# Input projection re-cut so the narrow column chunk comes last of the QKV chunks, with start-up loads and branch-phase waits adjusted

A Trainium2 kernel in raw Bass, reviewed for correctness before it was run.

## The reference

~~~python
import jax, jax.numpy as jnp
from jax import lax
import numpy as np
D_MODEL = 1024
BATCH = 1
SEQ = 256
DEPTH = 2
HEAD_DIM = 64
ROPE_THETA = 10000.0
NORM_EPS = 1e-6
A_HEADS = 8
IDX_HEADS = 4
IDX_DIM = 64
IDX_TOPK_MAX = 256
B_HEADS = 8
B_KV_HEADS = 2
WINDOW = 128
C_HEADS = 8
MOBA_BLOCK = 256
MOBA_TOPK = 3
C_Q_CHUNK = 64
Q_BLOCK = 128
N_BRANCH = 3
BRANCH_WIDTH = 8 * HEAD_DIM
D_FF = 4 * D_MODEL
IN_SIZES = (
    A_HEADS * HEAD_DIM, HEAD_DIM, HEAD_DIM,
    IDX_HEADS * IDX_DIM, IDX_DIM, IDX_HEADS,
    B_HEADS * HEAD_DIM, B_KV_HEADS * HEAD_DIM, B_KV_HEADS * HEAD_DIM,
    C_HEADS * HEAD_DIM, C_HEADS * HEAD_DIM, C_HEADS * HEAD_DIM,
    N_BRANCH * D_MODEL,
)
N_IN = sum(IN_SIZES)
kernel_name = 'hybrid_dsa_swa_moba_gated_block'
def rms_norm(x, g):
    xf = x.astype(jnp.float32)
    y = xf * lax.rsqrt(jnp.mean(xf * xf, axis=-1, keepdims=True) + NORM_EPS)
    return (y * g.astype(jnp.float32)).astype(x.dtype)
def rope_tables(seq, dim):
    inv = 1.0 / (ROPE_THETA ** (jnp.arange(0, dim, 2, dtype=jnp.float32) / dim))
    ang = jnp.arange(seq, dtype=jnp.float32)[:, None] * inv[None, :]
    return jnp.cos(ang), jnp.sin(ang)
def apply_rope(x, cos, sin):
    half = x.shape[-1] // 2
    x1, x2 = x[..., :half], x[..., half:]
    c = cos[None, :, None, :].astype(x.dtype)
    s = sin[None, :, None, :].astype(x.dtype)
    return jnp.concatenate([x1 * c - x2 * s, x1 * s + x2 * c], axis=-1)
def dsa_attention(q, k, v, q_idx, k_idx, w_idx):
    b, s, h, d = q.shape
    top_k = min(IDX_TOPK_MAX, s // 4)
    key_pos = jnp.arange(s)
    idx_scale = (IDX_DIM ** -0.5) * (IDX_HEADS ** -0.5)
    att_scale = d ** -0.5
    def one_block(i):
        start = i * Q_BLOCK
        qb = lax.dynamic_slice_in_dim(q, start, Q_BLOCK, axis=1)
        qib = lax.dynamic_slice_in_dim(q_idx, start, Q_BLOCK, axis=1)
        wb = lax.dynamic_slice_in_dim(w_idx, start, Q_BLOCK, axis=1)
        qpos = start + jnp.arange(Q_BLOCK)
        dots = jnp.einsum('bqhe,bse->bqhs', qib, k_idx).astype(jnp.float32)
        score = jnp.einsum('bqh,bqhs->bqs', wb.astype(jnp.float32), jax.nn.relu(dots)) * idx_scale
        causal = key_pos[None, :] <= qpos[:, None]
        score = jnp.where(causal[None], score, -jnp.inf)
        _, sel = lax.top_k(score, top_k)
        valid = sel <= qpos[None, :, None]
        k_sel = jax.vmap(lambda kk, ii: kk[ii])(k, sel)
        v_sel = jax.vmap(lambda vv, ii: vv[ii])(v, sel)
        logits = jnp.einsum('bqhd,bqkd->bqhk', qb, k_sel).astype(jnp.float32) * att_scale
        logits = jnp.where(valid[:, :, None, :], logits, -jnp.inf)
        p = jax.nn.softmax(logits, axis=-1).astype(v.dtype)
        return jnp.einsum('bqhk,bqkd->bqhd', p, v_sel)
    out = lax.map(one_block, jnp.arange(s // Q_BLOCK))
    return out.transpose(1, 0, 2, 3, 4).reshape(b, s, h * d)
def swa_sink_attention(q, k, v, sinks):
    b, s, hq, d = q.shape
    hkv = k.shape[2]
    g = hq // hkv
    nq = s // WINDOW
    qb = q.reshape(b, nq, WINDOW, hkv, g, d)
    pad = ((0, 0), (WINDOW, 0), (0, 0), (0, 0))
    kp = jnp.pad(k, pad).reshape(b, nq + 1, WINDOW, hkv, d)
    vp = jnp.pad(v, pad).reshape(b, nq + 1, WINDOW, hkv, d)
    kb = jnp.concatenate([kp[:, :-1], kp[:, 1:]], axis=2)
    vb = jnp.concatenate([vp[:, :-1], vp[:, 1:]], axis=2)
    logits = jnp.einsum('bnqhgd,bnkhd->bnhgqk', qb, kb).astype(jnp.float32) * (d ** -0.5)
    qpos = jnp.arange(nq)[:, None] * WINDOW + jnp.arange(WINDOW)[None, :]
    kpos = jnp.arange(nq)[:, None] * WINDOW - WINDOW + jnp.arange(2 * WINDOW)[None, :]
    diff = qpos[:, :, None] - kpos[:, None, :]
    mask = (diff >= 0) & (diff < WINDOW) & (kpos[:, None, :] >= 0)
    logits = jnp.where(mask[None, :, None, None], logits, -jnp.inf)
    sink = sinks.astype(jnp.float32).reshape(hkv, g)[None, None, :, :, None, None]
    sink = jnp.broadcast_to(sink, logits.shape[:-1] + (1,))
    p = jax.nn.softmax(jnp.concatenate([logits, sink], axis=-1), axis=-1)[..., :-1]
    out = jnp.einsum('bnhgqk,bnkhd->bnqhgd', p.astype(v.dtype), vb)
    return out.reshape(b, s, hq * d)
def moba_attention(q, k, v):
    b, s, h, d = q.shape
    nkb = -(-s // MOBA_BLOCK)
    pad = nkb * MOBA_BLOCK - s
    padw = ((0, 0), (0, pad), (0, 0), (0, 0))
    kbl = jnp.pad(k, padw).reshape(b, nkb, MOBA_BLOCK, h, d).transpose(0, 3, 1, 2, 4)
    vbl = jnp.pad(v, padw).reshape(b, nkb, MOBA_BLOCK, h, d).transpose(0, 3, 1, 2, 4)
    kmean = jnp.mean(kbl.astype(jnp.float32), axis=3)
    n_sel = min(MOBA_TOPK, nkb - 1)
    scale = d ** -0.5
    bi = jnp.arange(b)[:, None, None, None]
    hi = jnp.arange(h)[None, :, None, None]
    blk_ids = jnp.arange(nkb)
    def one_chunk(c):
        start = c * C_Q_CHUNK
        qc = lax.dynamic_slice_in_dim(q, start, C_Q_CHUNK, axis=1).transpose(0, 2, 1, 3)
        qpos = start + jnp.arange(C_Q_CHUNK)
        own = start // MOBA_BLOCK
        k_own = lax.dynamic_index_in_dim(kbl, own, axis=2, keepdims=False)
        v_own = lax.dynamic_index_in_dim(vbl, own, axis=2, keepdims=False)
        kpos_own = own * MOBA_BLOCK + jnp.arange(MOBA_BLOCK)
        l_own = jnp.einsum('bhqd,bhkd->bhqk', qc, k_own).astype(jnp.float32) * scale
        l_own = jnp.where((kpos_own[None, :] <= qpos[:, None])[None, None], l_own, -jnp.inf)
        if n_sel == 0:
            p_own = jax.nn.softmax(l_own, axis=-1).astype(v.dtype)
            out = jnp.einsum('bhqk,bhkd->bhqd', p_own, v_own)
            return out.transpose(0, 2, 1, 3)
        gate = jnp.einsum('bhqd,bhnd->bhqn', qc.astype(jnp.float32), kmean)
        gate = jnp.where((blk_ids < own)[None, None, None, :], gate, -jnp.inf)
        _, sel = lax.top_k(gate, n_sel)
        valid = sel < own
        k_sel = kbl[bi, hi, sel]
        v_sel = vbl[bi, hi, sel]
        l_sel = jnp.einsum('bhqd,bhqnkd->bhqnk', qc, k_sel).astype(jnp.float32) * scale
        l_sel = jnp.where(valid[..., None], l_sel, -jnp.inf).reshape(b, h, C_Q_CHUNK, n_sel * MOBA_BLOCK)
        p = jax.nn.softmax(jnp.concatenate([l_sel, l_own], axis=-1), axis=-1).astype(v.dtype)
        p_sel = p[..., :n_sel * MOBA_BLOCK].reshape(b, h, C_Q_CHUNK, n_sel, MOBA_BLOCK)
        p_own = p[..., n_sel * MOBA_BLOCK:]
        out = (jnp.einsum('bhqnk,bhqnkd->bhqd', p_sel, v_sel)
               + jnp.einsum('bhqk,bhkd->bhqd', p_own, v_own))
        return out.transpose(0, 2, 1, 3)
    out = lax.map(one_chunk, jnp.arange(s // C_Q_CHUNK))
    return out.transpose(1, 0, 2, 3, 4).reshape(b, s, h * d)
def hybrid_layer(x, cos, sin, norm1, w_in, sinks, w_branch, w_out, norm2, w_ff1, w_ff2):
    b, s, _ = x.shape
    h = rms_norm(x, norm1)
    proj = h @ w_in
    split_points = np.cumsum(np.array(IN_SIZES))[:-1].tolist()
    (aq, ak, av, iq, ik, iw, bq, bk, bv, cq, ck, cv, gates) = jnp.split(proj, split_points, axis=-1)
    aq = apply_rope(aq.reshape(b, s, A_HEADS, HEAD_DIM), cos, sin)
    ak = apply_rope(ak[:, :, None, :], cos, sin)[:, :, 0, :]
    iq = apply_rope(iq.reshape(b, s, IDX_HEADS, IDX_DIM), cos, sin)
    ik = apply_rope(ik[:, :, None, :], cos, sin)[:, :, 0, :]
    o_a = dsa_attention(aq, ak, av, iq, ik, iw)
    bq = apply_rope(bq.reshape(b, s, B_HEADS, HEAD_DIM), cos, sin)
    bk = apply_rope(bk.reshape(b, s, B_KV_HEADS, HEAD_DIM), cos, sin)
    bv = bv.reshape(b, s, B_KV_HEADS, HEAD_DIM)
    o_b = swa_sink_attention(bq, bk, bv, sinks)
    cq = apply_rope(cq.reshape(b, s, C_HEADS, HEAD_DIM), cos, sin)
    ck = apply_rope(ck.reshape(b, s, C_HEADS, HEAD_DIM), cos, sin)
    cv = cv.reshape(b, s, C_HEADS, HEAD_DIM)
    o_c = moba_attention(cq, ck, cv)
    branches = jnp.stack([o_a, o_b, o_c], axis=2)
    g = jax.nn.sigmoid(gates.reshape(b, s, N_BRANCH, D_MODEL))
    merged = jnp.sum(g * jnp.einsum('bsnc,ncd->bsnd', branches, w_branch), axis=2)
    x = x + merged @ w_out
    h2 = rms_norm(x, norm2)
    x = x + jnp.square(jax.nn.relu(h2 @ w_ff1)) @ w_ff2
    return x
def setup_inputs(seed: int = 0) -> dict:
    key = jax.random.key(seed)
    ks = jax.random.split(key, 10)
    f32 = jnp.float32
    x = jax.random.normal(ks[0], (BATCH, SEQ, D_MODEL), f32)
    norm1 = 1.0 + 0.01 * jax.random.normal(ks[1], (DEPTH, D_MODEL), f32)
    w_in = jax.random.normal(ks[2], (DEPTH, D_MODEL, N_IN), f32) * D_MODEL ** -0.5
    sinks = 0.5 * jax.random.normal(ks[3], (DEPTH, B_HEADS), f32)
    w_branch = jax.random.normal(ks[4], (DEPTH, N_BRANCH, BRANCH_WIDTH, D_MODEL), f32) * BRANCH_WIDTH ** -0.5
    w_out = jax.random.normal(ks[5], (DEPTH, D_MODEL, D_MODEL), f32) * D_MODEL ** -0.5
    norm2 = 1.0 + 0.01 * jax.random.normal(ks[6], (DEPTH, D_MODEL), f32)
    w_ff1 = jax.random.normal(ks[7], (DEPTH, D_MODEL, D_FF), f32) * D_MODEL ** -0.5
    w_ff2 = jax.random.normal(ks[8], (DEPTH, D_FF, D_MODEL), f32) * D_FF ** -0.5
    norm_f = 1.0 + 0.01 * jax.random.normal(ks[9], (D_MODEL,), f32)
    return {'x': x, 'norm1': norm1, 'w_in': w_in, 'sinks': sinks, 'w_branch': w_branch,
            'w_out': w_out, 'norm2': norm2, 'w_ff1': w_ff1, 'w_ff2': w_ff2, 'norm_f': norm_f}
def reference(x, norm1, w_in, sinks, w_branch, w_out, norm2, w_ff1, w_ff2, norm_f):
    cos, sin = rope_tables(x.shape[1], HEAD_DIM)
    for l in range(DEPTH):
        x = hybrid_layer(x, cos, sin, norm1[l], w_in[l], sinks[l], w_branch[l], w_out[l],
                         norm2[l], w_ff1[l], w_ff2[l])
    return rms_norm(x, norm_f)
_drawn_inputs = setup_inputs
def setup_inputs(seed=0):
    import zlib
    import numpy as np
    out = dict(_drawn_inputs(seed))
    spreads = {}
    factors = {'norm1': 3.817, 'sinks': 6.477, 'norm2': 4.346, 'norm_f': 5.637}
    for name, (base, spread) in spreads.items():
        noise = np.random.default_rng([zlib.crc32(name.encode()), seed]).standard_normal(out[name].shape)
        drawn = base * np.exp(spread * noise) if base else spread * noise
        out[name] = __import__('jax').numpy.asarray(drawn.astype(out[name].dtype))
    for name, factor in factors.items():
        out[name] = (out[name] * factor).astype(out[name].dtype)
    return out
~~~

## The kernel before

This version passed the check below.

Parts that the change does not touch are left out, as marked.

~~~python
from contextlib import ExitStack
import concourse.bass as bass
from concourse import mybir
F32 = mybir.dt.float32
F32R = mybir.dt.float32r
BF16 = mybir.dt.bfloat16
ALU = mybir.AluOpType
ACT = mybir.ActivationFunctionType
AX = mybir.AxisListType
P = 128
SEQ = 256
MT = SEQ // P
D = 1024
KT = D // P
HD = 64
DFF = 4096
LAYERS = 2
EPS = 1e-6
QKV = 3268
GATES = 3 * D
N_IN = QKV + GATES
CW = 512
KU = 4
SHORT = QKV % CW
CHUNKS = 1 + N_IN // CW
QKV_CHUNKS = 1 + QKV // CW
RING = 4
RAW = 2
FFC = DFF // CW
K_STRAIGHT = 10
K_GATES = 2 * QKV_CHUNKS
K_BRANCH = K_GATES + 2 * (GATES // CW)
K_OUT = K_BRANCH + 6
K_UP0 = K_OUT + 4
K_UP1 = K_UP0 + 2
K_LOOP = K_UP1 + RING
MLP_ROUNDS = (FFC - 2) // 2
K_DOWN7 = K_UP1 + RING * (FFC - 1)
UNITS = K_DOWN7 + 2
assert UNITS % RING == 0 and FFC % 2 == 0 and K_DOWN7 == K_LOOP + 2 * RING * MLP_ROUNDS
A_Q, A_K, A_V = 0, 512, 576
I_Q, I_K, I_W = 640, 896, 960
B_Q, B_K, B_V = 964, 1476, 1604
C_Q, C_K, C_V = 1732, 2244, 2756
SCALE = HD ** -0.5
IDX_SCALE = (64 ** -0.5) * (4 ** -0.5)
TOPK = SEQ // 4
ROUNDS = TOPK // 8
TAKEN = -3.0e38
MASKED = -1.0e30
STEPS = [("i", 0), ("i", 1)] + [(b, p) for b in "bca" for p in range(4)]
NS = len(STEPS)
Q_COL = {"a": A_Q, "i": I_Q, "b": B_Q, "c": C_Q}
BRANCHES = "bca"
BRANCH_INDEX = {"a": 0, "b": 1, "c": 2}
FIRST_A = STEPS.index(("a", 0))
def key_of(step):
# ... lines 58 to 62 left out
    if b == "b":
        return (B_K + HD * (p // 2), 1) if p % 2 == 0 else None
    return C_K + P * p, 2
KEY_JOB = {}
for _s in range(NS):
    KEY_JOB[_s] = (KEY_JOB[_s - 1] if _s else -1) + (key_of(_s) is not None)
T_JOBS = []
for _u in range(NS + 3):
    if _u < NS:
        T_JOBS.append(("q", _u))
        if key_of(_u):
            T_JOBS.append(("k", _u))
    if _u - 3 >= 2:
        T_JOBS.append(("o", _u - 3))
NT = len(T_JOBS)
NO = NS - 2
def value_col(branch, head):
    return {"a": A_V, "b": B_V + HD * (head // 4), "c": C_V + HD * head}[branch]
def program(nc, x, norm1, w_in, sinks, w_branch, w_out, norm2, w_ff1, w_ff2, norm_f, rope, masks,
            identity, out):
    win_v = w_in.rearrange("l (k p) n -> p (l k) n", p=P)
    wbr_v = w_branch.rearrange("l b (k p) n -> p (l b k) n", p=P)
    wout_v = w_out.rearrange("l (k p) n -> p (l k) n", p=P)
    wup_v = w_ff1.rearrange("l (k p) n -> p (l k) n", p=P)
    wdown_v = w_ff2.rearrange("l (k p) n -> p (l k) n", p=P)
    x_v = x.rearrange("b (m p) d -> p (b m) d", p=P)
    out_v = out.rearrange("b (m p) d -> p (b m) d", p=P)
    with ExitStack() as ctx:
        def sb(name, shape, dt=F32):
            return ctx.enter_context(nc.sbuf_tensor(name, shape, dt))
        def sem(name):
            return ctx.enter_context(nc.semaphore(name))
        bank = [ctx.enter_context(nc.psum_tensor(f"bank{i}", [P, 512], F32)) for i in range(8)]
# ... lines 96 to 194 left out
        wait_passed = sem("wait_passed")
        def proj_no(l, n):
            return l * (2 * CHUNKS) + (n + 1)
        def unit_no(l, k, it=None):
# ... lines 199 to 211 left out
        CONSTS = 4
        DVE_PER_LAYER = 1 + 2 * 4 + 1 + 4 * ROUNDS + 4 * NO + 4 + NO
        POOL_PER_LAYER = 2 * 3 + 5
        block = ctx.enter_context(nc.Block())
        @block.sync
        def _(sp):
            sp.sem_inc(lo_ready, RAW)
            sp.dma_start(xs[:, :, 0:CW], x_v[:, :, 0:CW]).then_inc(x_in[0], 16)
            def load(l, k, source, it=None, width=CW):
                sp.wait_ge(lo_ready, unit_no(l, k, it) + 1)
                sp.dma_start(raw[:, k % RAW, :, 0:width], source).then_inc(raw_in[k % RAW], 16)
            with sp.Fori(0, LAYERS) as l:
                sp.wait_ge(lo_ready, unit_no(l, 0) + 1)
                sp.dma_start(gain[:, 0, :], norm1[:, bass.ds(l * KT, KT)]).then_inc(small_in, 16)
                sp.dma_start(gain[:, 1, :], norm2[:, bass.ds(l * KT, KT)]).then_inc(small_in, 16)
                sp.dma_start(sink_raw[:, :], sinks[bass.ds(l, 1), :].to_broadcast([P, 8])).then_inc(small_in, 16)
                load(l, 0, win_v[:, bass.ds(l * KT, KU), 0:SHORT], width=SHORT)
                load(l, 1, win_v[:, bass.ds(l * KT + KU, KU), 0:SHORT], width=SHORT)
                with sp.Fori(0, (K_BRANCH - 2) // RING) as i:
                    for j in range(RING):
                        col = i * (2 * CW) + (SHORT + (j // 2) * CW)
                        load(l, 2 + j, win_v[:, bass.ds(l * KT + (j % 2) * KU, KU), bass.ds(col, CW)], it=i)
                for r in range(6):
                    c, b = r // 3, BRANCH_INDEX[BRANCHES[r % 3]]
                    load(l, K_BRANCH + r, wbr_v[:, bass.ds(l * 12 + b * KU, KU), c * CW:(c + 1) * CW])
                for r in range(4):
                    load(l, K_OUT + r, wout_v[:, bass.ds(l * KT + (r // 2) * KU, KU),
                                              (r % 2) * CW:(r % 2 + 1) * CW])
                for r in range(2):
                    load(l, K_UP0 + r, wup_v[:, bass.ds(l * KT + r * KU, KU), 0:CW])
                with sp.Fori(0, FFC - 1) as i:
                    for r in range(2):
                        load(l, K_UP1 + r, wup_v[:, bass.ds(l * KT + r * KU, KU), bass.ds((i + 1) * CW, CW)],
                             it=i)
                    for r in range(2):
                        load(l, K_UP1 + 2 + r, wdown_v[:, bass.ds(l * (DFF // P) + i * KU, KU),
                                                        r * CW:(r + 1) * CW], it=i)
                for r in range(2):
                    load(l, K_DOWN7 + r, wdown_v[:, bass.ds(l * (DFF // P) + (FFC - 1) * KU, KU),
                                                 r * CW:(r + 1) * CW])
            sp.wait_ge(act_t, 2 * FFC * LAYERS)
            sp.dma_start(gain_f, norm_f.rearrange("(o n) -> o n", o=1).to_broadcast([P, D])).then_inc(gf_in, 16)
            for c in range(2):
                sp.wait_ge(y_ready[0], c + 1)
                sp.dma_start(out_v[:, 0, c * CW:(c + 1) * CW],
                             normed[:, 0, c * CW:(c + 1) * CW]).then_inc(out_sent, 16)
            sp.wait_ge(out_sent, 16 * 2 * MT)
        @block.scalar
        def _(act):
            act.sem_inc(proj_ready, 1)
            act.dma_start(ident[:, :], identity).then_inc(ident_in, 16)
            act.wait_ge(zero_ready, 1)
            act.activation(table_out[:, :], zeros[:, 0:1], ACT.Exp).then_inc(table_ready, 1)
            act.wait_ge(raw_in[0], 16)
            act.dma_start(xs[:, :, CW:D], x_v[:, :, CW:D]).then_inc(x_in[1], 16)
            act.dma_start(rope_sb[:, :, :, :], rope).then_inc(const_in, 16)
            act.dma_start(mask_f, masks).then_inc(const_in, 16)
            def high(l, k, it=None, width=CW):
                n = l * (UNITS // RAW) + (k // RAW + 1)
                if it is not None:
                    n = n + it * (RING // RAW)
                act.wait_ge(raw_in[k % RAW], n * 16)
                act.wait_ge(mm_done, half_no(l, k - RING, 1, it))
                act.activation(w_hi[:, k % RING, :, 0:width], raw[:, k % RAW, :, 0:width],
                               ACT.Copy).then_inc(hi_ready, 1)
            def half_high(l, group, c, gains):
                for b in range(2):
                    act.wait_ge(half_t, l * 12 + (4 * group + 2 * c + b + 1))
                    src = bank[(6, 4)[c] + b]
                    kt = 4 * c + 2 * b
                    if gains is None:
                        act.activation(h_hi[:, kt:kt + 2, :], src[:, :].rearrange("p (a n) -> p a n", a=2),
                                       ACT.Copy, scale=0.5).then_inc(half_hi, 1)
                    else:
                        act.activation(h_hi[:, kt, :], src[:, 0:SEQ], ACT.Identity, bias=0.0,
                                       scale=gain[:, gains, kt:kt + 1])
                        act.activation(h_hi[:, kt + 1, :], src[:, SEQ:512], ACT.Identity, bias=0.0,
                                       scale=gain[:, gains, kt + 1:kt + 2]).then_inc(half_hi, 1)
            def sum_squares(l, which):
                for c in range(2):
                    act.wait_ge(x_ready, l * 8 + 4 * which + 2 * c + 2)
                    for m in range(MT):
                        act.activation(squares[:, m, c * CW:(c + 1) * CW], xs[:, m, c * CW:(c + 1) * CW],
                                       ACT.Square, scale=D ** -0.5, accum_out=ssq[:, c, m:m + 1]).then_inc(ssq_ready, 1)
            def take_proj(l, e, k, m, it=None):
                act.wait_ge(mm_done, half_no(l, k, m, it))
                src = bank[(2 * (e % 2) if e < 5 else 0) + m]
                if e < QKV_CHUNKS:
                    if e == 0:
                        dst, src = proj[:, m, 0:SHORT], src[:, 0:SHORT]
                    else:
                        lo = SHORT + (e - 1) * CW
                        dst = proj[:, m, lo:lo + CW]
                        src = src[:, :]
                    act.activation(dst, src, ACT.Identity, bias=0.0,
                                   scale=rstd[:, m:m + 1]).then_inc(proj_ready, 1)
                else:
                    g = e - QKV_CHUNKS
                    act.activation(gate[:, m, g * CW:(g + 1) * CW], src[:, :], ACT.Tanh, bias=0.0,
                                   scale=rstd_half[:, m:m + 1]).then_inc(proj_ready, 1)
            def take_t(l, kind, step):
                j = T_JOBS.index((kind, step))
                act.wait_ge(t_done, l * NT + j + 1)
                src = bank[6][:, 0:SEQ]
                if kind == "q":
                    act.activation(q_t[:, step % 2, :], src, ACT.Copy).then_inc(t_taken, 1)
                elif kind == "k":
                    act.activation(k_t[:, KEY_JOB[step] % 2, :], src, ACT.Copy).then_inc(t_taken, 1)
                else:
                    b, p = STEPS[step]
                    act.activation(br_hi[:, 4 * BRANCH_INDEX[b] + p, :], src, ACT.Copy).then_inc(t_taken, 1)
            def exponentials(l, s):
                par = s % 2
# ... lines 325 to 347 left out
                                   ACT.Copy).then_inc(act_t_hi, 1)
            def take_up(l, k, chunk, it=None, first_chunk=False):
                for m in range(MT):
                    act.wait_ge(mm_done, half_no(l, k + 1, m, it))
                    if not first_chunk:
                        act.wait_ge(sq_ready, l * 2 * FFC + chunk * 2)
                    act.activation(up_relu[:, m, :], bank[m][:, :], ACT.Relu,
                                   scale=rstd[:, m:m + 1]).then_inc(relu_ready, 1)
            with act.Fori(0, LAYERS) as l:
                high(l, 0, width=SHORT)
                act.wait_ge(small_in, l * 48 + 48)
                half_high(l, 0, 0, 0)
                high(l, 1, width=SHORT)
                half_high(l, 0, 1, 0)
                high(l, 2)
                sum_squares(l, 0)
                high(l, 3)
                act.wait_ge(rstd_ready, l * 2 + 1)
                for m in range(MT):
                    take_proj(l, 0, 1, m)
                with act.Fori(0, 2) as i:
                    for j in range(2):
                        high(l, 4 + 2 * j, it=i)
                        high(l, 5 + 2 * j, it=i)
                        for m in range(MT):
                            act.wait_ge(mm_done, half_no(l, 3 + 2 * j, m, i))
                            act.activation(proj[:, m, bass.ds(i * (2 * CW) + (SHORT + j * CW), CW)],
                                           bank[2 * (1 - j) + m][:, :], ACT.Identity, bias=0.0,
                                           scale=rstd[:, m:m + 1]).then_inc(proj_ready, 1)
                for u in range(K_OUT - K_STRAIGHT):
                    k = K_STRAIGHT + u
                    high(l, k + 2)
                    if u < NS:
                        take_t(l, "q", u)
                    if 1 <= u <= NS:
                        exponentials(l, u - 1)
                    if 4 <= u <= NS + 1:
                        take_probs(l, u - 2)
                    last = k < K_BRANCH and k % 2 == 1
                    e = k // 2
                    if k == K_GATES + 1:
                        act.wait_ge(rope_done, l * 5 + 5)
                        act.wait_ge(chosen, l * 2 + 1)
# ... lines 391 to 421 left out
                with act.Fori(0, MLP_ROUNDS) as i:
                    for a in range(2):
                        k = K_LOOP + RING * a
                        high(l, k + 2, it=i * 2)
                        high(l, k + 3, it=i * 2)
                        take_up(l, k, i * 2 + (2 + a), it=i * 2)
                        high(l, k + 4, it=i * 2)
                        hidden_high(l, i * 2 + (2 + a), a)
                        high(l, k + 5, it=i * 2)
            sum_squares(LAYERS - 1, 2)
            act.wait_ge(rstd_ready, 2 * LAYERS + 1)
            for c in range(2):
                act.wait_ge(gained[c], MT)
                cols = normed[:, 1, c * CW:(c + 1) * CW]
                act.activation(cols, cols, ACT.Identity, bias=0.0, scale=rstd[:, 1:2]).then_inc(y_ready[1], 1)
                act.wait_ge(y_ready[1], c + 1)
                act.dma_start(out_v[:, 1, c * CW:(c + 1) * CW], cols).then_inc(out_sent, 16)
        @block.vector
        def _(dve):
            dve.memset(zeros[:, :], 0.0).then_inc(zero_ready, 1)
            for c in range(2):
                dve.wait_ge(x_in[c], 16)
                dve.sem_inc(x_ready, 2)
            def low(l, k, it=None, width=CW):
                dve.wait_ge(hi_ready, unit_no(l, k, it) + 1)
                dve.tensor_tensor(w_lo[:, k % RING, :, 0:width], raw[:, k % RAW, :, 0:width],
                                  w_hi[:, k % RING, :, 0:width].bitcast(F32),
                                  ALU.subtract).then_inc(lo_ready, 1)
            def half_low(l, group, c, gains):
                for b in range(2):
                    dve.wait_ge(half_hi, l * 12 + (4 * group + 2 * c + b + 1))
                    src = bank[(6, 4)[c] + b]
                    kt = 4 * c + 2 * b
                    if gains is None:
                        dve.scalar_tensor_tensor(
                            h_lo[:, kt:kt + 2, :], src[:, :].rearrange("p (a n) -> p a n", a=2), 0.5,
                            h_hi[:, kt:kt + 2, :].bitcast(F32), ALU.mult, ALU.subtract).then_inc(half_lo, 1)
                        continue
                    for a in range(2):
# ... lines 461 to 463 left out
                    ins.then_inc(half_lo, 1)
            def add_to_x(l, c, k, banks):
                for m in range(MT):
                    dve.wait_ge(mm_done, half_no(l, k, m))
                    cols = xs[:, m, c * CW:(c + 1) * CW]
                    dve.tensor_tensor(cols, cols, bank[banks + m][:, :], ALU.add).then_inc(x_ready, 1)
            def maxima(l, own, s):
                par, b = s % 2, STEPS[s][0]
# ... lines 472 to 504 left out
            def normalise(l, own, s, n):
# ... lines 506 to 508 left out
                dve.tensor_tensor(
                    o_sb[:, par, :, :].rearrange("p m (h d) -> p (m h) d", h=2),
                    bank[7][:, 0:256].rearrange("p (a d) -> p a d", a=4),
                    row_inv[:, par, :].unsqueeze(2).to_broadcast([P, 4, HD]), ALU.mult).then_inc(o_ready, 1)
            def out_low(l, s):
                b, p = STEPS[s]
# ... lines 515 to 519 left out
            def index_scores(l, own, s):
                dve.wait_ge(exp_done, l * 4 * NS + 4 * s + 4)
                for j in range(2):
                    h = 2 * s + j
                    for m, lo, w in ((1, 0, 256), (0, 256, 128)):
# ... lines 525 to 529 left out
                        else:
                            dve.wait_ge(dve_step, own.value(l, own.n - 1))
                            dve.scalar_tensor_tensor(cols, relu_dots[:, h, lo:lo + w], wt, cols, ALU.mult,
                                                     ALU.add).then_inc(dve_step, own.one_more())
            def settled(l, own):
                dve.wait_ge(dve_step, own.value(l))
                dve.sem_inc(wait_passed, 1)
            def top_round(l, own):
                spans = ((0, 0, 256), (1, 256, 128))
                settled(l, own)
                for m, lo, w in spans:
                    dve.max(top8[:, m, :], picked[:, lo:lo + w]).then_inc(dve_step, own.one_more())
                settled(l, own)
                for m, lo, w in spans:
                    dve.match_replace(picked[:, lo:lo + w], top8[:, m, :], picked[:, lo:lo + w],
                                      TAKEN).then_inc(dve_step, own.one_more())
            with dve.Fori(0, LAYERS) as l:
                own = Count(DVE_PER_LAYER)
                low(l, 0, width=SHORT)
                dve.wait_ge(small_in, l * 48 + 48)
                half_low(l, 0, 0, 0)
                low(l, 1, width=SHORT)
                half_low(l, 0, 1, 0)
                low(l, 2)
                dve.tensor_scalar(sink_neg[:, :], sink_raw[:, :], -1.0, None,
                                  ALU.mult).then_inc(dve_step, own.one_more())
                low(l, 3)
                with dve.Fori(0, 2) as i:
                    for j in range(RING):
                        low(l, 4 + j, it=i)
                inverse = {}
                for u in range(K_OUT - K_STRAIGHT):
                    k = K_STRAIGHT + u
                    if 3 <= u <= NS:
                        maxima(l, own, u - 1)
                    low(l, k + 2)
                    if 1 <= u <= 2:
                        index_scores(l, own, u - 1)
# ... lines 568 to 587 left out
                    if k >= K_BRANCH:
                        r = k - K_BRANCH
                        c, b = r // 3, BRANCH_INDEX[BRANCHES[r % 3]]
                        for m in range(MT):
                            dve.wait_ge(mm_done, half_no(l, k, m))
                            dve.wait_ge(proj_ready, proj_no(l, 2 * CHUNKS))
                            dst = merged[:, m, c * CW:(c + 1) * CW] if r % 3 == 0 else part[:, m, :]
                            if r % 3:
# ... lines 596 to 635 left out
            dve.wait_ge(gf_in, 16)
            dve.wait_ge(x_ready, LAYERS * 8 + 4)
            for m in range(MT):
                dve.tensor_tensor(normed[:, m, CW:D], xs[:, m, CW:D], gain_f[:, CW:D],
# ... lines 640 to 643 left out
                cols = normed[:, 0, c * CW:(c + 1) * CW]
                dve.tensor_scalar(cols, cols, rstd[:, 0:1], None, ALU.mult).then_inc(y_ready[0], 1)
        @block.gpsimd
        def _(pool):
            for n, value in enumerate((-0.5, 0.5, EPS)):
                pool.memset(consts[:, n, :], value).then_inc(consts_set, 1)
            pool.wait_ge(consts_set, 3)
            pool.wait_ge(ident_in, 16)
            pool.tensor_scalar(ident_neg[:, :], ident[:, :], MASKED, None, ALU.mult).then_inc(const_ready, 1)
            pool.wait_ge(const_in, 32)
            pool.tensor_copy(mask_b[:, 0:2, :], mask_f).then_inc(const_ready, 1)
            pool.tensor_copy(causal_f[:, :], mask_f[:, 0, :]).then_inc(const_ready, 1)
            pool.tensor_scalar(causal_bias[:, :], mask_f[:, 0, :], MASKED, None, ALU.mult).then_inc(const_ready, 1)
            def inverse_rms(count, done, final=False):
                pool.wait_ge(ssq_ready, count * 4)
                pool.tensor_tensor(var[:, 0, :], ssq[:, 0, :], ssq[:, 1, :], ALU.add).then_inc(pool_step, 1)
                pool.wait_ge(pool_step, done(1))
                pool.tensor_tensor(var[:, 1, :], var[:, 0, :], consts[:, 2, :], ALU.add).then_inc(pool_step, 1)
                pool.wait_ge(pool_step, done(2))
                power = pool.tensor_tensor(rstd[:, :], var[:, 1, :], consts[:, 0, :], ALU.pow)
                if final:
                    power.then_inc(rstd_ready, 1)
                    return
                power.then_inc(pool_step, 1)
                pool.wait_ge(pool_step, done(3))
                pool.tensor_tensor(rstd_half[:, :], rstd[:, :], consts[:, 1, :], ALU.mult).then_inc(rstd_ready, 1)
            sections = ((A_Q, 9, 2, ((8, 0),)), (I_Q, 5, 3, ((4, 1),)), (B_Q, 10, 4, ((8, 2), (9, 3))),
                        (C_Q, 8, 5, ()), (C_K, 8, 6, ()))
            with pool.Fori(0, LAYERS) as l:
                inverse_rms(l * 2 + 1, lambda n: l * POOL_PER_LAYER + n)
                for n, (col, heads, chunks, shared) in enumerate(sections):
                    if n:
                        pool.wait_ge(rope_done, l * 5 + n)
                    pool.wait_ge(proj_ready, proj_no(l, 2 * chunks))
                    v = proj[:, :, col:col + heads * HD].rearrange("p m (h d) -> p m h d", d=HD)
                    t1 = rt1[:, 0:2 * heads * HD].rearrange("p (m h d) -> p m h d", m=MT, d=HD)
                    t2 = rt2[:, 0:2 * heads * HD].rearrange("p (m h d) -> p m h d", m=MT, d=HD)
                    cs = rope_sb[:, :, 0, :].unsqueeze(2).to_broadcast([P, MT, heads, HD])
                    sn = rope_sb[:, :, 1, :].unsqueeze(2)
                    half = HD // 2
                    pool.tensor_tensor(t1, v, cs, ALU.mult)
                    pool.tensor_tensor(t2[:, :, :, 0:half], v[:, :, :, half:HD],
                                       sn[:, :, :, 0:half].to_broadcast([P, MT, heads, half]), ALU.mult)
                    pool.tensor_tensor(t2[:, :, :, half:HD], v[:, :, :, 0:half],
                                       sn[:, :, :, half:HD].to_broadcast([P, MT, heads, half]),
                                       ALU.mult).then_inc(pool_step, 1)
                    pool.wait_ge(pool_step, l * POOL_PER_LAYER + (3 + n + 1))
# ... lines 691 to 706 left out
                inverse_rms(l * 2 + 2, lambda n: l * POOL_PER_LAYER + (8 + n))
                def square(chunk, first=False):
                    for m in range(MT):
                        pool.wait_ge(relu_ready, l * 2 * FFC + chunk * 2 + m + 1)
                        if not first:
                            pool.wait_ge(act_t, l * 2 * FFC + chunk * 2)
                        pool.tensor_tensor(up_sq[:, m, :], up_relu[:, m, :], up_relu[:, m, :],
                                           ALU.mult).then_inc(sq_ready, 1)
                square(0, first=True)
                square(1)
                with pool.Fori(0, MLP_ROUNDS) as i:
                    for a in range(2):
                        square(i * 2 + (2 + a))
            pool.wait_ge(gf_in, 16)
            pool.wait_ge(x_ready, LAYERS * 8 + 2)
            for m in range(MT):
                pool.tensor_tensor(normed[:, m, 0:CW], xs[:, m, 0:CW], gain_f[:, 0:CW],
                                   ALU.mult).then_inc(gained[0], 1)
            inverse_rms(2 * LAYERS + 1, lambda n: LAYERS * POOL_PER_LAYER + n, final=True)
        @block.tensor
        def _(pe):
            pe.wait_ge(ident_in, 16)
            pe.sem_inc(mm_done, 2 * RING)
            def unit(l, k, left_hi, left_lo, banks, first, last, it=None, width=CW, free=None, pauses=None,
                     left=None):
                slot, n = k % RING, 0
                pe.wait_ge(lo_ready, unit_no(l, k, it) + 1 + RAW)
                for m in range(MT):
                    if free:
                        free(m)
                    for kt in range(KU):
                        if left and m == 0 and kt % 2 == 0:
                            left(kt // 2)
                        rows = slice(m * P, (m + 1) * P)
                        for p, (a, w) in enumerate(((left_hi, w_hi), (left_hi, w_lo), (left_lo, w_hi))):
                            if pauses and n % 4 == 0 and n // 4 in pauses:
                                pauses[n // 4]()
                            n += 1
                            ins = pe.matmul(bank[banks + m][:, 0:width], a[:, kt, rows],
                                            w[:, slot, kt, 0:width],
                                            start=first and kt == 0 and p == 0,
                                            stop=last and kt == KU - 1 and p == 2)
                    ins.then_inc(mm_done, 1)
            def rows_of(t, n):
                return t[:, KU * n:KU * (n + 1), :]
            def transpose_half(l, group, c, src):
                for b in range(2):
                    for a in range(2):
# ... lines 755 to 819 left out
            def values(l, s):
# ... lines 821 to 823 left out
                if b == "c":
                    pe.wait_ge(proj_ready, proj_no(l, 2 * QKV_CHUNKS))
                if s > 2:
                    pe.wait_ge(o_ready, l * NO + s - 2)
                for n in range(4):
                    col = value_col(b, 2 * p + n % 2)
                    blocks = 2 if n < 2 else 1
                    for kb in range(blocks):
                        at = 3 * (n % 2) + (kb if n < 2 else 2)
                        ins = pe.matmul(bank[7][:, n * HD:(n + 1) * HD], prob_t[:, at * P:(at + 1) * P],
                                        proj[:, kb, col:col + HD], start=kb == 0, stop=kb == blocks - 1)
                ins.then_inc(pv_done, 1)
            with pe.Fori(0, LAYERS) as l:
                pe.wait_ge(x_ready, l * 8 + 2)
                transpose_half(l, 0, 0, xs)
                for r in range(2):
                    pauses = {}
                    if r == 0:
                        def x_half():
                            pe.wait_ge(x_ready, l * 8 + 4)
                            transpose_half(l, 0, 1, xs)
                        pauses[4] = x_half
                    def left(b):
                        pe.wait_ge(half_lo, l * 12 + 2 * r + b + 1)
                    unit(l, r, rows_of(h_hi, r), rows_of(h_lo, r), 0, r == 0, r == 1, width=SHORT,
                         pauses=pauses, left=left)
                with pe.Fori(0, 2) as i:
                    for j in range(RING):
                        banks = 2 - 2 * (j // 2)
                        def free(m, j=j):
                            if j == 0:
                                pe.wait_ge(proj_ready, proj_no(l, 0) + i * 4)
                            if j == 2:
                                pe.wait_ge(proj_ready, proj_no(l, m + 1) + i * 4)
                        unit(l, 2 + j, rows_of(h_hi, j % 2), rows_of(h_lo, j % 2), banks, j % 2 == 0, j % 2 == 1,
                             it=i, free=free)
                for u in range(K_OUT - K_STRAIGHT):
                    k = K_STRAIGHT + u
                    pauses = {}
                    if 1 <= u <= NS:
                        pauses[0] = lambda: scores(l, u - 1)
                    if u < NS:
                        pauses[1] = lambda: t_job(l, "q", u)
                        if key_of(u):
                            pauses[3] = lambda: t_job(l, "k", u)
                    if 4 <= u <= NS + 1:
                        pauses[2] = lambda: transpose_probs(l, u - 2)
                        pauses[4] = lambda: values(l, u - 2)
                    if 5 <= u <= NS + 2:
                        pauses[5] = lambda: t_job(l, "o", u - 3)
                    if k < K_BRANCH:
                        e, r = k // 2, k % 2
                        def free(m):
                            if r == 0:
                                pe.wait_ge(proj_ready, proj_no(l, 2 * (e - 1) + m + 1))
                        unit(l, k, rows_of(h_hi, r), rows_of(h_lo, r), 0, r == 0, r == 1, free=free, pauses=pauses)
                        continue
                    r = k - K_BRANCH
                    b = BRANCH_INDEX[BRANCHES[r % 3]]
                    if r == 0:
                        pe.wait_ge(proj_ready, proj_no(l, 2 * CHUNKS))
                        pe.wait_ge(exp_done, (l + 1) * (4 * NS))
                    if r == 2:
                        pe.wait_ge(ot_lo, (l + 1) * NO)
                    elif r < 2:
                        pe.wait_ge(ot_lo, l * NO + 4 * (r + 1))
                    def free(m):
                        if r >= 2:
                            pe.wait_ge(part_ready, l * 12 + 2 * (r - 2) + m + 1)
                    if r == 4:
                        def merged_half():
                            pe.wait_ge(part_added, l * 8 + 4)
                            transpose_half(l, 1, 0, merged)
                        pauses[3] = merged_half
                    unit(l, k, rows_of(br_hi, b), rows_of(br_lo, b), 2 * (r % 2), True, True, free=free,
                         pauses=pauses)
                for r in range(4):
                    pauses = {}
                    if r == 1:
                        def merged_half():
                            pe.wait_ge(part_added, l * 8 + 8)
                            transpose_half(l, 1, 1, merged)
                        pauses[2] = merged_half
                    if r == 3:
                        def x_half():
                            pe.wait_ge(x_ready, l * 8 + 6)
                            transpose_half(l, 2, 0, xs)
                        pauses[2] = x_half
                    def free(m):
                        if r < 2:
                            pe.wait_ge(part_ready, l * 12 + 8 + 2 * r + m + 1)
                    def left(b):
                        if r % 2 == 0:
                            pe.wait_ge(half_lo, l * 12 + 4 + r + b + 1)
                    unit(l, K_OUT + r, rows_of(h_hi, r // 2), rows_of(h_lo, r // 2), 2 * (r % 2), r < 2, r >= 2,
                         free=free, pauses=pauses, left=left)
                def up(k, chunk, it=None, pause=None, first_chunk=False):
                    for r in range(2):
                        pauses = {}
                        if first_chunk and r == 0:
                            def x_half():
                                pe.wait_ge(x_ready, l * 8 + 8)
                                transpose_half(l, 2, 1, xs)
                            pauses[3] = x_half
                        if r == 1 and pause:
                            pauses[0] = pause
                        def free(m):
                            if r == 0 and not first_chunk:
                                pe.wait_ge(relu_ready, l * 2 * FFC + chunk * 2)
                        def left(b):
                            if first_chunk:
                                pe.wait_ge(half_lo, l * 12 + 8 + 2 * r + b + 1)
                        unit(l, k + r, rows_of(h_hi, r), rows_of(h_lo, r), 0, r == 0, r == 1, it=it, free=free,
                             pauses=pauses, left=left)
                def transpose_hidden(chunk):
                    pe.wait_ge(sq_ready, l * 2 * FFC + chunk * 2 + 2)
                    for b in range(2):
# ... lines 941 to 945 left out
                        ins.then_inc(act_t, 1)
                def down(k, chunk, parity, it=None, last=False):
                    for r in range(2):
                        def left(b):
                            if r == 0:
                                pe.wait_ge(act_t_lo, l * 2 * FFC + chunk * 2 + b + 1)
# ... lines 952 to 984 left out
def kernel(x, norm1, w_in, sinks, w_branch, w_out, norm2, w_ff1, w_ff2, norm_f):
# ... lines 986 to 995 left out
    aps = [nc.dram_tensor(n, a.shape, mybir.dt.from_np(a.dtype), kind="ExternalInput").ap()
           for n, a in arrays.items()]
    out = nc.dram_tensor("out_0", (1, SEQ, D), F32, kind="ExternalOutput").ap()
# ... lines 999 to 1002 left out
~~~

## The change

The QKV projection has 3268 columns, which is six full 512-column chunks and one of 196. The change moves the 196-column chunk from first to last, so the kernel opens with full-width weight units and chunk boundaries fall on multiples of 512, and `width_of` now picks the width of every unit. The second half of `x` is requested as soon as the first has landed, and GpSimd instead of VectorE announces it, so VectorE can begin splitting weights earlier. At the start of the branch products, TensorE waits per bank for the last gate chunk and waits for the exponentials only when it reaches banks 2 and 3.

~~~diff
--- before.py
+++ after.py
@@ -21,14 +21,15 @@
 N_IN = QKV + GATES
 CW = 512
 KU = 4
 SHORT = QKV % CW
-CHUNKS = 1 + N_IN // CW
 QKV_CHUNKS = 1 + QKV // CW
+CHUNKS = QKV_CHUNKS + GATES // CW
 RING = 4
 RAW = 2
 FFC = DFF // CW
 K_STRAIGHT = 10
+K_SHORT = 2 * (QKV_CHUNKS - 1)
 K_GATES = 2 * QKV_CHUNKS
 K_BRANCH = K_GATES + 2 * (GATES // CW)
 K_OUT = K_BRANCH + 6
 K_UP0 = K_OUT + 4
@@ -75,8 +76,10 @@
     if _u - 3 >= 2:
         T_JOBS.append(("o", _u - 3))
 NT = len(T_JOBS)
 NO = NS - 2
+def width_of(k, it):
+    return SHORT if it is None and k in (K_SHORT, K_SHORT + 1) else CW
 def value_col(branch, head):
     return {"a": A_V, "b": B_V + HD * (head // 4), "c": C_V + HD * head}[branch]
 def program(nc, x, norm1, w_in, sinks, w_branch, w_out, norm2, w_ff1, w_ff2, norm_f, rope, masks,
             identity, out):
@@ -224,14 +227,20 @@
                 sp.wait_ge(lo_ready, unit_no(l, 0) + 1)
                 sp.dma_start(gain[:, 0, :], norm1[:, bass.ds(l * KT, KT)]).then_inc(small_in, 16)
                 sp.dma_start(gain[:, 1, :], norm2[:, bass.ds(l * KT, KT)]).then_inc(small_in, 16)
                 sp.dma_start(sink_raw[:, :], sinks[bass.ds(l, 1), :].to_broadcast([P, 8])).then_inc(small_in, 16)
-                load(l, 0, win_v[:, bass.ds(l * KT, KU), 0:SHORT], width=SHORT)
-                load(l, 1, win_v[:, bass.ds(l * KT + KU, KU), 0:SHORT], width=SHORT)
-                with sp.Fori(0, (K_BRANCH - 2) // RING) as i:
+                def load_in(k, col, it=None):
+                    rows = bass.ds(l * KT + (k % 2) * KU, KU)
+                    w = width_of(k, it)
+                    load(l, k, win_v[:, rows, bass.ds(col, w)], it=it, width=w)
+                with sp.Fori(0, K_SHORT // RING) as i:
                     for j in range(RING):
-                        col = i * (2 * CW) + (SHORT + (j // 2) * CW)
-                        load(l, 2 + j, win_v[:, bass.ds(l * KT + (j % 2) * KU, KU), bass.ds(col, CW)], it=i)
+                        load_in(j, i * (2 * CW) + (j // 2) * CW, it=i)
+                for r in range(2):
+                    load_in(K_SHORT + r, QKV - SHORT)
+                with sp.Fori(0, (K_BRANCH - K_GATES) // RING) as i:
+                    for j in range(RING):
+                        load_in(K_GATES + j, i * (2 * CW) + (QKV + (j // 2) * CW), it=i)
                 for r in range(6):
                     c, b = r // 3, BRANCH_INDEX[BRANCHES[r % 3]]
                     load(l, K_BRANCH + r, wbr_v[:, bass.ds(l * 12 + b * KU, KU), c * CW:(c + 1) * CW])
                 for r in range(4):
@@ -261,13 +270,14 @@
             act.sem_inc(proj_ready, 1)
             act.dma_start(ident[:, :], identity).then_inc(ident_in, 16)
             act.wait_ge(zero_ready, 1)
             act.activation(table_out[:, :], zeros[:, 0:1], ACT.Exp).then_inc(table_ready, 1)
-            act.wait_ge(raw_in[0], 16)
+            act.wait_ge(x_in[0], 16)
             act.dma_start(xs[:, :, CW:D], x_v[:, :, CW:D]).then_inc(x_in[1], 16)
             act.dma_start(rope_sb[:, :, :, :], rope).then_inc(const_in, 16)
             act.dma_start(mask_f, masks).then_inc(const_in, 16)
-            def high(l, k, it=None, width=CW):
+            def high(l, k, it=None):
+                width = width_of(k, it)
                 n = l * (UNITS // RAW) + (k // RAW + 1)
                 if it is not None:
                     n = n + it * (RING // RAW)
                 act.wait_ge(raw_in[k % RAW], n * 16)
@@ -296,15 +306,10 @@
             def take_proj(l, e, k, m, it=None):
                 act.wait_ge(mm_done, half_no(l, k, m, it))
                 src = bank[(2 * (e % 2) if e < 5 else 0) + m]
                 if e < QKV_CHUNKS:
-                    if e == 0:
-                        dst, src = proj[:, m, 0:SHORT], src[:, 0:SHORT]
-                    else:
-                        lo = SHORT + (e - 1) * CW
-                        dst = proj[:, m, lo:lo + CW]
-                        src = src[:, :]
-                    act.activation(dst, src, ACT.Identity, bias=0.0,
+                    width = width_of(k, it)
+                    act.activation(proj[:, m, e * CW:e * CW + width], src[:, 0:width], ACT.Identity, bias=0.0,
                                    scale=rstd[:, m:m + 1]).then_inc(proj_ready, 1)
                 else:
                     g = e - QKV_CHUNKS
                     act.activation(gate[:, m, g * CW:(g + 1) * CW], src[:, :], ACT.Tanh, bias=0.0,
@@ -353,12 +358,12 @@
                         act.wait_ge(sq_ready, l * 2 * FFC + chunk * 2)
                     act.activation(up_relu[:, m, :], bank[m][:, :], ACT.Relu,
                                    scale=rstd[:, m:m + 1]).then_inc(relu_ready, 1)
             with act.Fori(0, LAYERS) as l:
-                high(l, 0, width=SHORT)
+                high(l, 0)
                 act.wait_ge(small_in, l * 48 + 48)
                 half_high(l, 0, 0, 0)
-                high(l, 1, width=SHORT)
+                high(l, 1)
                 half_high(l, 0, 1, 0)
                 high(l, 2)
                 sum_squares(l, 0)
                 high(l, 3)
@@ -370,9 +375,9 @@
                         high(l, 4 + 2 * j, it=i)
                         high(l, 5 + 2 * j, it=i)
                         for m in range(MT):
                             act.wait_ge(mm_done, half_no(l, 3 + 2 * j, m, i))
-                            act.activation(proj[:, m, bass.ds(i * (2 * CW) + (SHORT + j * CW), CW)],
+                            act.activation(proj[:, m, bass.ds(i * (2 * CW) + (1 + j) * CW, CW)],
                                            bank[2 * (1 - j) + m][:, :], ACT.Identity, bias=0.0,
                                            scale=rstd[:, m:m + 1]).then_inc(proj_ready, 1)
                 for u in range(K_OUT - K_STRAIGHT):
                     k = K_STRAIGHT + u
@@ -438,12 +443,12 @@
                 act.dma_start(out_v[:, 1, c * CW:(c + 1) * CW], cols).then_inc(out_sent, 16)
         @block.vector
         def _(dve):
             dve.memset(zeros[:, :], 0.0).then_inc(zero_ready, 1)
-            for c in range(2):
-                dve.wait_ge(x_in[c], 16)
-                dve.sem_inc(x_ready, 2)
-            def low(l, k, it=None, width=CW):
+            dve.wait_ge(x_in[0], 16)
+            dve.sem_inc(x_ready, 2)
+            def low(l, k, it=None):
+                width = width_of(k, it)
                 dve.wait_ge(hi_ready, unit_no(l, k, it) + 1)
                 dve.tensor_tensor(w_lo[:, k % RING, :, 0:width], raw[:, k % RAW, :, 0:width],
                                   w_hi[:, k % RING, :, 0:width].bitcast(F32),
                                   ALU.subtract).then_inc(lo_ready, 1)
@@ -544,12 +549,12 @@
                     dve.match_replace(picked[:, lo:lo + w], top8[:, m, :], picked[:, lo:lo + w],
                                       TAKEN).then_inc(dve_step, own.one_more())
             with dve.Fori(0, LAYERS) as l:
                 own = Count(DVE_PER_LAYER)
-                low(l, 0, width=SHORT)
+                low(l, 0)
                 dve.wait_ge(small_in, l * 48 + 48)
                 half_low(l, 0, 0, 0)
-                low(l, 1, width=SHORT)
+                low(l, 1)
                 half_low(l, 0, 1, 0)
                 low(l, 2)
                 dve.tensor_scalar(sink_neg[:, :], sink_raw[:, :], -1.0, None,
                                   ALU.mult).then_inc(dve_step, own.one_more())
@@ -649,8 +654,10 @@
                 pool.memset(consts[:, n, :], value).then_inc(consts_set, 1)
             pool.wait_ge(consts_set, 3)
             pool.wait_ge(ident_in, 16)
             pool.tensor_scalar(ident_neg[:, :], ident[:, :], MASKED, None, ALU.mult).then_inc(const_ready, 1)
+            pool.wait_ge(x_in[1], 16)
+            pool.sem_inc(x_ready, 2)
             pool.wait_ge(const_in, 32)
             pool.tensor_copy(mask_b[:, 0:2, :], mask_f).then_inc(const_ready, 1)
             pool.tensor_copy(causal_f[:, :], mask_f[:, 0, :]).then_inc(const_ready, 1)
             pool.tensor_scalar(causal_bias[:, :], mask_f[:, 0, :], MASKED, None, ALU.mult).then_inc(const_ready, 1)
@@ -666,13 +673,14 @@
                     return
                 power.then_inc(pool_step, 1)
                 pool.wait_ge(pool_step, done(3))
                 pool.tensor_tensor(rstd_half[:, :], rstd[:, :], consts[:, 1, :], ALU.mult).then_inc(rstd_ready, 1)
-            sections = ((A_Q, 9, 2, ((8, 0),)), (I_Q, 5, 3, ((4, 1),)), (B_Q, 10, 4, ((8, 2), (9, 3))),
-                        (C_Q, 8, 5, ()), (C_K, 8, 6, ()))
+            sections = ((A_Q, 9, ((8, 0),)), (I_Q, 5, ((4, 1),)), (B_Q, 10, ((8, 2), (9, 3))),
+                        (C_Q, 8, ()), (C_K, 8, ()))
             with pool.Fori(0, LAYERS) as l:
                 inverse_rms(l * 2 + 1, lambda n: l * POOL_PER_LAYER + n)
-                for n, (col, heads, chunks, shared) in enumerate(sections):
+                for n, (col, heads, shared) in enumerate(sections):
+                    chunks = -(-(col + heads * HD) // CW)
                     if n:
                         pool.wait_ge(rope_done, l * 5 + n)
                     pool.wait_ge(proj_ready, proj_no(l, 2 * chunks))
                     v = proj[:, :, col:col + heads * HD].rearrange("p m (h d) -> p m h d", d=HD)
@@ -726,11 +734,10 @@
         @block.tensor
         def _(pe):
             pe.wait_ge(ident_in, 16)
             pe.sem_inc(mm_done, 2 * RING)
-            def unit(l, k, left_hi, left_lo, banks, first, last, it=None, width=CW, free=None, pauses=None,
-                     left=None):
-                slot, n = k % RING, 0
+            def unit(l, k, left_hi, left_lo, banks, first, last, it=None, free=None, pauses=None, left=None):
+                slot, n, width = k % RING, 0, width_of(k, it)
                 pe.wait_ge(lo_ready, unit_no(l, k, it) + 1 + RAW)
                 for m in range(MT):
                     if free:
                         free(m)
@@ -844,9 +851,9 @@
                             transpose_half(l, 0, 1, xs)
                         pauses[4] = x_half
                     def left(b):
                         pe.wait_ge(half_lo, l * 12 + 2 * r + b + 1)
-                    unit(l, r, rows_of(h_hi, r), rows_of(h_lo, r), 0, r == 0, r == 1, width=SHORT,
+                    unit(l, r, rows_of(h_hi, r), rows_of(h_lo, r), 0, r == 0, r == 1,
                          pauses=pauses, left=left)
                 with pe.Fori(0, 2) as i:
                     for j in range(RING):
                         banks = 2 - 2 * (j // 2)
@@ -879,16 +886,17 @@
                         unit(l, k, rows_of(h_hi, r), rows_of(h_lo, r), 0, r == 0, r == 1, free=free, pauses=pauses)
                         continue
                     r = k - K_BRANCH
                     b = BRANCH_INDEX[BRANCHES[r % 3]]
-                    if r == 0:
-                        pe.wait_ge(proj_ready, proj_no(l, 2 * CHUNKS))
+                    if r == 1:
                         pe.wait_ge(exp_done, (l + 1) * (4 * NS))
                     if r == 2:
                         pe.wait_ge(ot_lo, (l + 1) * NO)
                     elif r < 2:
                         pe.wait_ge(ot_lo, l * NO + 4 * (r + 1))
                     def free(m):
+                        if r == 0:
+                            pe.wait_ge(proj_ready, proj_no(l, 2 * CHUNKS - 1 + m))
                         if r >= 2:
                             pe.wait_ge(part_ready, l * 12 + 2 * (r - 2) + m + 1)
                     if r == 4:
                         def merged_half():
~~~

## The check

The check is the build for the chip, then a run in the instruction-level simulator with its race detector on. The run must end, and the outputs must be finite and agree with the reference within bounds. The ways it can end:

A. it passes
B. a data race: two accesses to the same memory (SBUF, PSUM or DRAM) that nothing orders, a PSUM bank conflict among them
C. a semaphore race: a wait that different increments can meet, or an increment or clear that is not ordered with a wait and can change what the wait sees
D. deadlock or hang: instructions wait on each other for ever, whether the build finds the cycle, the simulator stops, or the run times out
E. NaN or inf turns up in an output or on the way
F. wrong values: finite, but they differ from the reference by more than the check allows
G. a read of memory that was never written or still holds another tile's data, or an access out of bounds
H. the build refuses the kernel: no space, an operand or instruction that the hardware rules do not allow, or a check of the builder such as low-precision accumulation
I. the chip stops the program with an error

## The review, before the run

**Constants.** SHORT = 196, QKV_CHUNKS = 7 and CHUNKS = 7 + 6 = 13, as before. K_SHORT = 12, K_GATES = 14, K_BRANCH = 26, K_OUT = 32.

**Loads.** Three trips of four give units 0–11, then 12 and 13, then three trips of four give 14–25. Columns end at 2048+512+512 = 3072, then 3072+196 = 3268, then 2048+3268+512+512 = 6340 = N_IN. Raw slot and row parity still follow `k % 2`. In bounds, with the same number of increments.

**Widths.** Looped calls pass `it`, so they get 512. Units 12 and 13 are handled with `it=None` by `high(l, k + 2)`, `low(l, k + 2)` and `unit(l, k, …)`, so all three use 196. `take_proj` for e = 6 reads 196 columns at 3072. No unwritten weight or PSUM column is read.

**Chunks against consumers.** The ceiling gives 2, 2, 4, 5, 6 for section ends 576, 960, 1604, 2244, 2756. Every section is covered, and its in-place rope stays out of columns ScalarE has yet to write. I_W (960–963) is in chunk 1. B_V (1604–1731) is in chunk 3, which TensorE has waited for by k = 10. C_V still waits for all 14 increments.

**Banks.** Chunk 0 uses banks 0/1, the loop alternates 2/3 and 0/1, and e ≥ 5 uses 0/1; `take_proj` agrees. At r = 0, `proj_no(l, 2 * CHUNKS - 1 + m)` asks for 25 then 26 increments, matching chunk 12's m = 0 then m = 1, so each bank is evacuated first. Banks 2/3 are first written at r = 1, now behind the `exp_done` wait. No new PSUM conflict.

**Start-up progress.** GpSimd waits on `x_in[1]`, whose DMA ScalarE issues after `x_in[0]` and the table activation. Neither needs GpSimd's later work. No cycle.

**Least trusted: `x_ready`.** Before, VectorE made both initial increments in program order, so value 2 could only mean the first half and 4 both halves. Now VectorE does `dve.wait_ge(x_in[0], 16)` then `dve.sem_inc(x_ready, 2)`, while GpSimd does `pool.wait_ge(x_in[1], 16)` then `pool.sem_inc(x_ready, 2)`.

In layer 0, TensorE waits `pe.wait_ge(x_ready, l * 8 + 2)`, which is 2, and ScalarE's `sum_squares` also waits for 2 at c = 0. Either increment of 2 meets that wait alone. ScalarE's `act.wait_ge(x_in[0], 16)` orders the second DMA after the arrival of the first half. It does not order GpSimd's increment after VectorE's, because nothing passes from VectorE's `sem_inc` to GpSimd.

The data would survive either order, since the second DMA is issued only after `x_in[0]` is full. A value race is therefore unlikely. The semaphore itself is still ambiguous: two unordered producers, and a wait for less than their sum. GpSimd's increment is also unordered with TensorE's wait for 2.

The rest of the code avoids this shape. `lo_ready` has two producers, SP and VectorE, but VectorE's increments follow SP's through load, `raw_in` and `hi_ready`. `out_sent` has two, but its wait is for the total. `y_ready` has one semaphore per engine. `x_ready` waits for 4 need both increments, and VectorE's later additions follow them through `mm_done`, so only the waits for 2 are exposed.

**Numerics.** The three-product split and accumulation order per output column are unchanged.

Chances: A 29%, B 4%, C 59%, D 2%, E 0.5%, F 2%, G 1%, H 2%, I 0.5%.

Forecast: C

## The result

The version failed with a semaphore race.

~~~text
SemaphoreRace: Pool (I-2418) increments semaphore 112:x_ready from 2 to 4 and is not ordered after PE (I-2671)'s wait for it >= 2, which can be met by DVE (I-1395) (incremented it to 2) and also by this update: on hardware the wait may pass after either.
~~~

## The repair

A later version passed the same check. Against the failing version:

~~~diff
--- before.py
+++ after.py
@@ -650,18 +650,19 @@
                 dve.tensor_scalar(cols, cols, rstd[:, 0:1], None, ALU.mult).then_inc(y_ready[0], 1)
         @block.gpsimd
         def _(pool):
             for n, value in enumerate((-0.5, 0.5, EPS)):
                 pool.memset(consts[:, n, :], value).then_inc(consts_set, 1)
             pool.wait_ge(consts_set, 3)
             pool.wait_ge(ident_in, 16)
             pool.tensor_scalar(ident_neg[:, :], ident[:, :], MASKED, None, ALU.mult).then_inc(const_ready, 1)
             pool.wait_ge(x_in[1], 16)
+            pool.wait_ge(x_ready, 2)
             pool.sem_inc(x_ready, 2)
             pool.wait_ge(const_in, 32)
             pool.tensor_copy(mask_b[:, 0:2, :], mask_f).then_inc(const_ready, 1)
             pool.tensor_copy(causal_f[:, :], mask_f[:, 0, :]).then_inc(const_ready, 1)
             pool.tensor_scalar(causal_bias[:, :], mask_f[:, 0, :], MASKED, None, ALU.mult).then_inc(const_ready, 1)
             def inverse_rms(count, done, final=False):
                 pool.wait_ge(ssq_ready, count * 4)
                 pool.tensor_tensor(var[:, 0, :], ssq[:, 0, :], ssq[:, 1, :], ALU.add).then_inc(pool_step, 1)
                 pool.wait_ge(pool_step, done(1))
~~~

## Why

The fault is in `x_ready`, the semaphore that announces the two halves of `x`. Before the change VectorE made both announcements in one loop, `for c in range(2):`, each a `dve.wait_ge(x_in[c], 16)` followed by `dve.sem_inc(x_ready, 2)`. Program order on one engine fixed their sequence: 2 always meant the first half and 4 meant both.

The change splits the pair. VectorE keeps `dve.wait_ge(x_in[0], 16)` and `dve.sem_inc(x_ready, 2)`. GpSimd gets `pool.wait_ge(x_in[1], 16)` and `pool.sem_inc(x_ready, 2)`.

TensorE's first wait in the layer loop is `pe.wait_ge(x_ready, l * 8 + 2)`, which is 2 at `l` = 0. Each of the two increments adds 2, so either one alone lifts the semaphore from 0 to 2 and passes that wait.

The chain from the data to GpSimd's increment is this: `x_in[0]` full, then `act.wait_ge(x_in[0], 16)`, then the second load, then `x_in[1]` full. VectorE's `sem_inc` also follows `x_in[0]`, but on a separate branch. No edge leads from it to GpSimd's increment, and none leads from TensorE's wait to that increment.

In the simulated run the intended order occurred: the message has DVE raising the value to 2 and Pool raising it "from 2 to 4". The detector objects because nothing enforces that order. The wait "can be met by DVE (I-1395) (incremented it to 2) and also by this update".

The repair is one line, `pool.wait_ge(x_ready, 2)`, placed before GpSimd's `sem_inc`. When GpSimd reaches its increment, VectorE's has already been counted. TensorE's wait may still be observed late, at value 4, but passing it now always implies that VectorE's increment happened.

That is a cure of the ambiguity, because it adds the missing edge. It introduces no cycle: VectorE's increment needs only its `zeros` memset and `x_in[0]`. GpSimd's new wait can be met only by VectorE, since GpSimd's own increment comes after it.

The rest of the change has nothing to do with the failure. `width_of`, `K_SHORT`, the reordered loads, the chunk counts from the ceiling, the move of the `exp_done` wait to `r == 1` and the per-bank `proj_ready` wait all stand unchanged in the version that passed. The new `act.wait_ge(x_in[0], 16)` is not a cause either; it is what orders the second load behind the first.

Other cures would be one semaphore per half, or returning both increments to VectorE; in this form both are not run. The evidence does not show what outputs the failing version would have produced, since the race is the failure reported.

## On a chip

On the code shown, no harm to the data follows from this race. The second half's load is issued only after `x_in[0]` reaches 16, so even if GpSimd's increment came first, the first-half columns, which by its arguments `transpose_half(l, 0, 0, xs)` reads after the wait for 2, would already be in `xs`; that helper's body is left out. This rests on the code and on the Trainium skill's page "DMA: Bandwidth & Descriptors", which says that the full count of 16 means all the data has landed; no chip run is shown.

## The review in hindsight

The review named the cause and the right letter. The deciding step was to ask what a bare value of 2 proves once two engines each add 2, and then to look for an edge from one `sem_inc` to the other: "nothing passes from VectorE's `sem_inc` to GpSimd". It also kept data safety apart from semaphore ambiguity, and did not let the harmless data order excuse the race.

One statement went too far. It counted ScalarE's `sum_squares` wait for 2 among the exposed ones: "Either increment of 2 meets that wait alone". In the layer loop, `sum_squares(l, 0)` comes after `half_high(l, 0, 1, 0)`, which waits for `half_t` at 3 and 4 in layer 0. By the printed call order, TensorE produces that second half inside `x_half`, behind `pe.wait_ge(x_ready, l * 8 + 4)`. The body of `transpose_half` is left out, but on this reading both increments precede ScalarE's wait, and only TensorE's wait was exposed. The tool named only TensorE's wait.

## What to carry to other kernels

When increments of one counting semaphore move from one engine to two, check every wait for less than their sum. Program order no longer says which increment met it. Ordering the data that the increments announce is not enough for the race detector; if both increments stay on one semaphore, check that the later producer has an edge from the earlier increment, such as a wait on the semaphore's earlier value before it adds its own. Before calling a wait exposed, also check which earlier waits on the same engine already imply all the increments.
